# A change to a kernel

A Trainium2 kernel in raw Bass. Each change is traced through the code before it is run; then its result is given, and at the end why.

## The inputs

From the reference program:

~~~python
D_MODEL = 1024
BATCH = 1
SEQ = 512
DEPTH = 1
PLE_DIM = 256
HEAD_DIM = 64
MOBA_HEADS = 8
MOBA_BLOCK = 256
MOBA_TOPK = 3
MOBA_Q_CHUNK = 32
NSA_HEADS = 8
NSA_KV_GROUPS = 2
NSA_HPG = NSA_HEADS // NSA_KV_GROUPS
NSA_CMP_LEN = 32
NSA_CMP_STRIDE = 16
NSA_CMP_HIDDEN = 2 * HEAD_DIM
NSA_SEL_BLOCK = 64
NSA_SEL_TOPN = 16
NSA_WINDOW = 512
NSA_Q_CHUNK = 64
WIN_Q_BLOCK = 128
REL_BUCKETS = 32
REL_MAX_DIST = 128
N_ATTN_HEADS = MOBA_HEADS + NSA_HEADS
MOBA_WIDTH = MOBA_HEADS * HEAD_DIM
NSA_WIDTH = NSA_HEADS * HEAD_DIM
NSA_KV_WIDTH = NSA_KV_GROUPS * HEAD_DIM
NSA_GATE_COLS = 3 * NSA_HEADS
MERGE_COLS = 2 * D_MODEL
IN_SIZES = (MOBA_WIDTH, MOBA_WIDTH, MOBA_WIDTH, NSA_WIDTH) + (NSA_KV_WIDTH,) * 6 + (NSA_GATE_COLS, MERGE_COLS)
IN_COLS = 3 * MOBA_WIDTH + NSA_WIDTH + 6 * NSA_KV_WIDTH + NSA_GATE_COLS + MERGE_COLS
D_FF = 128 * (-(-8 * D_MODEL // (3 * 128)))
CONV_W = 3
RMS_EPS = 1e-6
SCALE = HEAD_DIM ** -0.5
kernel_name = 'hybrid_moba_nsa_convffn_ple'
~~~

The reference program's inputs, by name, type and shape:

~~~text
x: float32 [1, 512, 1024]
p: float32 [1, 1, 512, 256]
rel_bias: float32 [16, 32]
attn_norm: float32 [1, 1024]
w_in: float32 [1, 1024, 4888]
moba_q_gain: float32 [1, 64]
moba_k_gain: float32 [1, 64]
nsa_q_gain: float32 [1, 64]
nsa_k_gain: float32 [1, 3, 64]
cmp_pos_k: float32 [1, 32, 64]
cmp_w1_k: float32 [1, 2048, 128]
cmp_w2_k: float32 [1, 128, 64]
cmp_pos_v: float32 [1, 32, 64]
cmp_w1_v: float32 [1, 2048, 128]
cmp_w2_v: float32 [1, 128, 64]
w_br_moba: float32 [1, 512, 1024]
w_br_nsa: float32 [1, 512, 1024]
w_o: float32 [1, 1024, 1024]
ffn_norm: float32 [1, 1024]
w_up: float32 [1, 1024, 5632]
conv_w: float32 [1, 3, 5632]
conv_b: float32 [1, 5632]
w_down: float32 [1, 2816, 1024]
w_ple_gate: float32 [1, 1024, 1024]
w_ple: float32 [1, 256, 1024]
~~~

## The kernel

This version passes the check below. Parts that the changes do not touch are left out, as marked.

~~~python
import itertools
from contextlib import ExitStack
import numpy as np
import concourse.bass as bass
from concourse import mybir
ALU = mybir.AluOpType
ACT = mybir.ActivationFunctionType
F32 = mybir.dt.float32
F32R = mybir.dt.float32r
I32 = mybir.dt.int32
AX = mybir.AxisListType.X
P = 128
S, D, DH = 512, 1024, 64
NT, KT = S // P, D // P
# ... lines 15 to 20 left out
CW = 384
C_MQ, C_MK, C_NQ, C_KC, C_KS, C_NG, C_MG = 0, 512, 1536, 2048, 2304, 2816, 2840
NPAIR = 8
NGATE = 2 * D // P
EPS = 1e-6
BIG = 1e30
PITCH = 640
NREP = 16
# ... lines 29 to 52 left out
def layer(nc, A, out):
# ... lines 54 to 60 left out
    def ucols(w):
        return {0: 2 * P + 24, 6: 2 * P}.get(w, CW)
# ... lines 63 to 83 left out
    gate_end = {j: t for t, (j, kts) in GATE.items() if kts[-1] == KT - 1}
# ... lines 85 to 104 left out
        for half in range(2):
# ... lines 106 to 146 left out
    RING = 8
    TAIL = [(k, slice(0, S)) for k in range(7)] + [(7, slice(0, 256)), (7, slice(256, 512))]
    x_d = A["x"].rearrange("b (t p) d -> (b t) p d", p=P)
# ... lines 150 to 158 left out
    pl_d = A["w_ple"].rearrange("l (k p) n -> (l k) p n", p=P)
    w1_d = [A["cmp_w1_k"].rearrange("l (c p) h -> p (l c) h", p=P), A["cmp_w1_v"].rearrange("l (c p) h -> p (l c) h", p=P)]
    skew_d = nc.dram_tensor("skew", [16, NREP, PITCH], F32, kind="Internal").ap()
    gate_d = nc.dram_tensor("gates", [NGATE, P, S], F32, kind="Internal").ap()
    y_d = nc.dram_tensor("ys", [NPAIR, P, S], F32, kind="Internal").ap()
    pp_d = nc.dram_tensor("pps", [2 * NT, P, S], F32, kind="Internal").ap()
    with ExitStack() as ctx:
        def sem(n):
            return ctx.enter_context(nc.semaphore(n))
# ... lines 168 to 174 stand in the diff
        def r3(o, a, b, arena=R):
# ... lines 176 to 178 left out
        hTh, hTl = r3(0, KT, S), r3(4096, KT, S)
        Wh, Wl = r3(8192, KT, CW), r3(8192 + KT * CW, KT, CW)
        Gh = [r3(14336, KT, P), r3(7296, KT, P, AR)]
        Gl = [r3(15360, KT, P), r3(8320, KT, P, AR)]
# ... lines 183 to 188 stand in the diff
        KCh, KCl = r3(7168, 2, 32, AR), r3(7232, 2, 32, AR)
# ... lines 190 to 195 left out
        raw = f3(0, KT, CW)
# ... lines 197 to 199 left out
        xnat = f3(4096, NT, D)
        tcmp = f3(6144, 4, S)
        qkv = f3(8192, NT, CW)
# ... lines 203 to 206 left out
        gstage = F[:, 12288:12800]
# ... lines 208 to 211 left out
        rows = f3(9216, 3, P)
# ... lines 213 to 230 left out
        ident = F[:, 12800:12928]
        cst = F[:, 12928:13168]
        gsig = F[:, 13168:13264].rearrange("p (t c) -> p t c", t=NT)
        st = F[:, 13264:13392]
        rq = F[:, 13392:13408]
        ones = F[:, 13408:13536]
# ... lines 237 to 241 left out
        neg8 = st[:, 100:102]
# ... lines 243 to 248 stand in the diff
        x_in = [sem(f"x_in{i}") for i in range(NT)]
        const_in, rbt_in, w2c_in = sem("const_in"), sem("rbt_in"), sem("w2c_in")
        raw0_in = [sem("raw0_in0"), sem("raw0_in1")]
# ... lines 252 to 256 left out
        y_out, g_out = sem("y_out"), sem("g_out")
        y_in = sem("y_in")
# ... lines 259 to 265 stand in the diff
        hT_hi, hT_lo = sem("hT_hi"), sem("hT_lo")
        cst_done = sem("cst_done")
# ... lines 268 to 270 left out
        w_used, gate_filled = sem("w_used"), sem("gate_filled")
        dup_pool, dup_act = sem("dup_pool"), sem("dup_act")
        qkv_done = sem("qkv_done")
        sq_done, ss_done = sem("sq_done"), sem("ss_done")
        guess_done, root_done = sem("guess_done"), sem("root_done")
# ... lines 276 to 282 stand in the diff
        strip_c_clear, strip_c_done, ones_again = sem("strip_c_clear"), sem("strip_c_done"), sem("ones_again")
# ... lines 284 to 305 left out
        tok_sum, rdiag_done, bc_mm, bc_done = sem("tok_sum"), sem("rdiag_done"), sem("bc_mm"), sem("bc_done")
# ... lines 307 to 314 left out
        def wait_weights(eng, w, kt):
            if w == 0:
                eng.wait_ge(w0_lo, kt + 1)
            else:
                eng.wait_ge(w_lo[kt % 2], KT // 2 * (w - 1) + kt // 2 + 1)
# ... lines 320 to 326 stand in the diff
                    eng.wait_ge(w_used, (KT - 1) * (w - 1) + kt + 1)
                else:
                    eng.wait_ge(proj_filled, 4 * w)
        def proj_bank(w, tt):
            if w == 0:
                return (0, 1, 4, 5)[tt]
            if w in (3, 4, 5):
                return 7 * (tt % 2)
            return 6 if w <= 2 and tt % 2 and (w, tt) != (2, 3) else 0
# ... lines 336 to 343 left out
        def vec_bank(w, x):
# ... lines 345 to 352 stand in the diff
            return (n - 4) // 2, (0 if br == "slc" else 1)
# ... lines 354 to 379 left out
            return {"cmp": 0, "slc": 1, "win": 2}[br]
# ... lines 381 to 388 stand in the diff
                        wait_weights(sp, w - 1, kt)
                    if w <= 4:
                        n = w - 1
                        src = win[kt][:, 0:1536].rearrange("p (a c) -> p a c", a=3)[:, :, n * P:(n + 1) * P]
                        sp.dma_start(raw[:, kt, :].rearrange("p (a c) -> p a c", a=3), src).then_inc(raw_in[kt], 16)
                    else:
                        n = w - 5
                        if w == 6:
                            src = win[kt][:, C_NQ:C_NQ + 512].rearrange("p (a b c) -> p a b c", a=2, b=2)[:, :, 1, :]
                            sp.dma_start(raw[:, kt, 0:2 * P].rearrange("p (a c) -> p a c", a=2), src).then_inc(raw_in[kt], 16)
                        else:
                            sp.dma_start(raw[:, kt, 0:P], win[kt][:, C_NQ + n * P:C_NQ + (n + 1) * P]).then_inc(raw_in[kt], 16)
                            g = n // 2
                            src = win[kt][:, C_KS:C_KS + 512].rearrange("p (b v c) -> p v b c", b=2, v=2)
                            dst = raw[:, kt, P:P + 256].rearrange("p (v b c) -> p v b c", v=2, b=2)
                            for v in range(2):
                                sp.dma_start(dst[:, v], src[:, v, :, g * DH:(g + 1) * DH]).then_inc(raw_in[kt], 16)
            def load_strips(n):
                if n >= 2:
                    sp.wait_ge(biased, last_t[n - 2] + 1)
                for e in range(2):
                    h = 2 * n + e
                    src = bass.AP(tensor=skew_d.tensor, offset=h * NREP * PITCH + P - 1, ap=[[PITCH - P // NREP, NREP], [-1, P // NREP], [1, S]])
                    sp.dma_start(strip[:, n % 2, e, :], src).then_inc(strip_in[n % 2], 16)
            def load_gate_weights(j):
# ... lines 414 to 416 left out
                sp.dma_start(graw[:, :, :], A["w_in"].rearrange("l (k p) n -> p (l k) n", p=P)[
                    :, :, C_MG + j * P:C_MG + (j + 1) * P]).then_inc(graw_in, 16)
            def spill_gate(j):
                sp.wait_ge(gate_tanh, j + 1)
                sp.dma_start(gate_d[j], gstage).then_inc(g_out, 16)
# ... lines 422 to 436 stand in the diff
                    sp.wait_ge(w2_lo, c - RING + 1)
                dst = raw2[:, c % RING, :]
                n0, n1 = a * 512, (a + 1) * 512
                src = {"bra": lambda: brm[kt][:, n0:n1], "brb": lambda: brn[kt][:, n0:n1], "wo": lambda: wo_d[kt][:, n0:n1],
                       "ple": lambda: pl_d[kt][:, n0:n1], "dn": lambda: dn_d[kt][:, n0:n1], "pg": lambda: pg_d[kt][:, n0:n1],
                       "up": lambda: up_d[kt][:, :, a * 256:(a + 1) * 256]}[kind]()
# ... lines 443 to 459 stand in the diff
                width = part.shape[1]
                sp.dma_start(skew_d[:, :, c0:c0 + width], part.unsqueeze(1).broadcast_to([16, NREP, width])).then_inc(skew_out, 16)
            spill_gate(0)
            load_unit(2, range(KT))
# ... lines 464 to 550 left out
            for i, (k, cs) in enumerate(TAIL):
                sp.wait_ge(o_done, i + 1)
                ng, tt = k // 4, k % 4
                part = slice(ng * 512 + cs.start, ng * 512 + cs.stop)
# ... lines 555 to 559 left out
        def _(pool):
# ... lines 561 to 586 left out
            def split_chunk(c):
                pool.wait_ge(w2_hi, c + 1)
                pool.tensor_tensor(W2l[:, c % RING, :], raw2[:, c % RING, :], W2h[:, c % RING, :].bitcast(F32),
                                   ALU.subtract).then_inc(w2_lo, 1)
            def scale(t):
# ... lines 592 to 597 left out
                if s["br"] == "own":
                    pool.tensor_scalar(p_, p_, r, 1.0, ALU.mult, ALU.mult).then_inc(scaled, 1)
                else:
                    h = cat(s["br"]) * HN + 2 * (s["n"] - 4) + s["e"]
                    pool.tensor_scalar(p_, p_, r, gsig[:, s["i"], h:h + 1], ALU.mult, ALU.mult).then_inc(scaled, 1)
            def root(w, half, rounds):
# ... lines 604 to 607 left out
                for i in rounds:
                    done = 12 * number + 4 * i
                    pool.tensor_tensor(a, y, y, ALU.mult).then_inc(root_done, 1)
                    pool.wait_ge(root_done, done + 1)
                    pool.tensor_tensor(a, a, v, ALU.mult).then_inc(root_done, 1)
                    pool.wait_ge(root_done, done + 2)
                    pool.tensor_scalar(a, a, -0.5, 1.5, ALU.mult, ALU.add).then_inc(root_done, 1)
                    pool.wait_ge(root_done, done + 3)
# ... lines 616 to 622 stand in the diff
            split_gate(0)
            pool.wait_ge(rbt_in, 16)
            pool.wait_ge(pool_const, 9)
            for b, (lo, hi) in enumerate(bucket_edges()):
                ins = pool.tensor_scalar(rtab[:, S - hi:S - lo], rbt[:, b:b + 1].broadcast_to([16, hi - lo]), -1.0, None, ALU.mult)
            ins.then_inc(rtab_done, 1)
            pool.wait_ge(cst_done, 1)
            for tt in range(2):
                pool.wait_ge(qkv_done, tt + 1)
# ... lines 632 to 671 left out
            pool.memset(ones, 1.0).then_inc(ones_again, 1)
            for c in range(NC):
                if c >= 4:
                    if c == 4:
                        pool.wait_ge(gate_filled, NGATE)
                    if c < RING:
                        pool.wait_ge(yt_hi, 2 * (c - 4) + 1)
                        pool.tensor_tensor(yTl[:, 2 * (c - 4), :], ytmp[:, 2 * (c - 4), :], yTh[:, 2 * (c - 4), :].bitcast(F32),
                                           ALU.subtract).then_inc(yt_lo[0], 1)
# ... lines 681 to 683 left out
                for mg in range(1):
                    for m in range(4):
                        if mg == 0 and c == cidx[("wo", mg, KT - 1)] + 7:
# ... lines 687 to 690 left out
                            else:
                                pool.wait_ge(ssq_done, kt)
# ... lines 693 to 708 stand in the diff
                    act.wait_ge(gsig_tanh, 1)
                if w > 1:
# ... lines 711 to 717 stand in the diff
                    nc.scalar.activation(Wh[:, kt, 0:ucols(w)], raw[:, kt, 0:ucols(w)], ACT.Copy).then_inc(w_hi, 1)
            def squares_tile(w, tt):
                q = (w - 2) * NT + tt
                act.wait_ge(qkv_done, 4 * w + tt + 1)
# ... lines 722 to 725 left out
                nc.scalar.activation(sqt2[:, q % 2, 0:nvec(w) * DH], qkv[:, tt, 0:nvec(w) * DH], ACT.Square).then_inc(sq_done, 1)
            def squares(w):
                k = nvec(w)
                act.wait_ge(qkv_done, 4 * w + 4)
                act.wait_ge(cmp_hidden, 1)
                nc.scalar.activation(sq[:, :, 0:k * DH], qkv[:, :, 0:k * DH], ACT.Square).then_inc(sq_done, 1)
            def vec_high(x):
                act.wait_ge(vec_filled, vec_number(1, x))
                c = column(1, x)
                dst, g = (QQ[0][:, c, :], GQ) if c < 2 else (Kh[:, 0, c - 2, :], GQ + 1)
                nc.scalar.activation(dst, PS[:, vec_bank(1, x), :], ACT.Copy, scale=cst[:, g:g + 1]).then_inc(vec_hi, 1)
            def tile_high(w, tt):
# ... lines 738 to 741 left out
                for v0, v1, kind, sl, g in vec_groups(w):
                    dst = QQ[sl][:, :, q] if kind == "q" else Kh[:, sl, v0 - 2:v1 - 2, q]
                    ins = nc.scalar.activation(dst, PS[:, 1, P * v0:P * v1].rearrange("p (v c) -> p v c", v=v1 - v0), ACT.Copy, scale=cst[:, g:g + 1])
                ins.then_inc(vec_hi, 1)
            def exp(t):
                s = STEPS[t]
                act.wait_ge(biased, t + 1)
                if s["br"] == "cmp":
                    pc = prob[:, t % 4, :].rearrange("p (q c) -> p q c", q=NT)[:, :, 0:2 * 32]
                    nc.scalar.activation(pc, pc, ACT.Exp, scale=-1.0).then_inc(exped, 1)
                else:
                    nk = P * (s["i"] + 1)
                    nc.scalar.activation(prob[:, t % 4, 0:nk], prob[:, t % 4, 0:nk], ACT.Exp, bias=mneg[:, t % 4:t % 4 + 1],
                                         scale=-1.0, accum_out=rsum[:, t % 4:t % 4 + 1]).then_inc(exped, 1)
# ... lines 756 to 766 left out
            def take_probs(t):
# ... lines 768 to 772 left out
                if s["br"] == "cmp":
                    nc.scalar.activation(PT[:, u % 4, 0, :], PS[:, 4 + t % 2, :], ACT.Copy).then_inc(pt_done, 1)
                else:
# ... lines 776 to 785 stand in the diff
                nc.scalar.activation(Gh[j % 2], graw, ACT.Copy).then_inc(g_hi, 1)
            def split_chunk(c):
# ... lines 788 to 790 left out
                if c == 0:
# ... lines 792 to 815 stand in the diff
            take_gate(0)
# ... lines 817 to 831 left out
            act.wait_ge(pool_const, 9)
# ... lines 833 to 978 left out
        def _(dve):
# ... lines 980 to 996 left out
            def rsqrt(y, src, inv_n, wdt, parts=P):
                v, a = st[0:parts, 40:40 + wdt], st[0:parts, 60:60 + wdt]
                first_guess(y, v, a, src, inv_n)
                for _ in range(3):
                    newton(y, v, a)
            def w_high(w, kts):
                for kt in kts:
                    wait_unit(dve, w, kt)
                    nc.vector.tensor_copy(Wh[:, kt, 0:ucols(w)], raw[:, kt, 0:ucols(w)]).then_inc(w_hi, 1)
            def w_low(w, kts):
                c = ucols(w)
                for kt in kts:
                    if kt % 2 == 0:
                        dve.wait_ge(w_hi, KT * w + kt + 1)
                        nc.vector.tensor_tensor(Wl[:, kt, 0:c], raw[:, kt, 0:c], Wh[:, kt, 0:c].bitcast(F32), ALU.subtract).then_inc(w_lo[0], 1)
            def split_unit(w, kts):
                for k0 in kts[::2]:
                    w_high(w, range(k0, k0 + 2))
                    w_low(w, range(k0, k0 + 2))
            def gate_high(j):
                dve.wait_ge(graw_in, 16 * (j + 1))
                if j > 1:
                    dve.wait_ge(gate_filled, j - 1)
                nc.vector.tensor_copy(Gh[j % 2], graw).then_inc(g_hi, 1)
# ... lines 1021 to 1045 stand in the diff
                nc.vector.tensor_copy(tcmp[DH:P, x, 0:S - 1], PS[DH:P, vec_bank(0, x), 1:S]).then_inc(tcmp_b, 1)
# ... lines 1047 to 1052 stand in the diff
                k, q = nvec(w), (w - 2) * NT + tt
                dve.wait_ge(sq_done, q + 2)
                nc.vector.reduce_sum(ss[:, k * tt:k * (tt + 1)], sqt2[:, q % 2, 0:k * DH].rearrange("p (v c) -> p v c", v=k), AX).then_inc(ss_done, 1)
            def norm_first():
# ... lines 1057 to 1062 stand in the diff
                for half in range(2):
                    v = slice(half, 4, 2)
                    for a in range(2):
                        ins = nc.vector.tensor_tensor(qn[:, :, v, a * DH:(a + 1) * DH], i[:, :, v, :],
                                                      r[:, :, v].unsqueeze(3).broadcast_to([P, NT, 2, DH]), ALU.mult)
                    ins.then_inc(norm_done, 1)
            def guess(w, half):
                c = slice(8 * half, 8 * half + 8)
                dve.wait_ge(ss_done, NT * (w - 2) + 2 * half + 2)
                if w > 2:
                    dve.wait_ge(norm_done, norm_number(w - 1, 2 * half + 1))
                first_guess(rq[:, c], st[:, 40:56][:, c], st[:, 60:76][:, c], ss[:, c], 1.0 / DH, guess_done)
            def normalise(w, tt):
# ... lines 1076 to 1081 left out
                nc.vector.tensor_tensor(o, i, r, ALU.mult).then_inc(norm_done, 1)
# ... lines 1083 to 1091 left out
            def tile_low(w, tt):
                q = slice(P * tt, P * (tt + 1))
                dve.wait_ge(vec_hi, vec_number(w, tt) - 4)
                for v0, v1, kind, sl, g in vec_groups(w):
                    r0 = DH if kind == "q" else 0
                    hi = QQ[sl][r0:P, :, q] if kind == "q" else Kh[:, sl, v0 - 2:v1 - 2, q]
                    dst = hi if kind == "q" else Kl[:, sl, v0 - 2:v1 - 2, q]
# ... lines 1099 to 1101 left out
            def bias(t):
# ... lines 1103 to 1109 left out
                if s["br"] != "cmp":
                    nk = P * (i + 1)
                    nc.vector.tensor_tensor_reduce(out=prob[:, t % 4, 0:nk], in0=PS[:, 2 + t % 2, 0:nk], in1=strip[:, n % 2, e, S - nk:S],
                                                   scale=1.0, scalar=3e38, op0=ALU.add, op1=ALU.min,
                                                   accum_out=mneg[:, t % 4:t % 4 + 1]).then_inc(biased, 1)
# ... lines 1115 to 1160 left out
            for g in range(2):
                ins = nc.vector.scalar_tensor_tensor(out=KCl[:, g, 0:NCMP], in0=PS[:, cmp_bank["turned"], 32 * g:32 * g + NCMP], scalar=cst[:, GQ + 3:GQ + 4],
                                                     in1=KCh[:, g, 0:NCMP].bitcast(F32), op0=ALU.mult, op1=ALU.subtract)
# ... lines 1164 to 1168 left out
            for t in range(T + LAG):
                n, k, w = (STEPS[t]["n"], STEPS[t]["k"], STEPS[t]["n"] + 2) if t < T else (NPAIR, 0, 0)
                if t < T:
# ... lines 1172 to 1177 stand in the diff
                    tile_low(*TURN[t - 1])
# ... lines 1179 to 1184 left out
                for j, end in gate_end.items():
# ... lines 1186 to 1189 left out
                if T - 2 <= t < T + 1:
                    m = 2 * (t - T + 2) + 1
                    dve.wait_ge(yt_hi, m + 1)
                    nc.vector.tensor_tensor(yTl[:, m, :], ytmp[:, m, :], yTh[:, m, :].bitcast(F32), ALU.subtract).then_inc(yt_lo[1], 1)
# ... lines 1194 to 1201 left out
            nc.vector.tensor_tensor(yTl[:, 7, :], PS[:, 6, :], yTh[:, 7, :].bitcast(F32), ALU.subtract).then_inc(y_evac, 1)
# ... lines 1203 to 1273 left out
            for mg in range(2):
                for m in range(4):
                    i = 4 * mg + m
                    dve.wait_ge(chunk_done, cidx[("dn", mg, NF - 1)] + 1)
                    nc.vector.tensor_tensor(x1T[:, i, :], PS[:, 4 * mg + m, :], x1T[:, i, :], ALU.add).then_inc(x2_done, 1)
                for kt in range(4 * mg, 4 * mg + 4):
                    dve.wait_ge(x2_hi, kt + 1)
                    nc.vector.tensor_tensor(h2l[:, kt, :], x1T[:, kt, :], h2h[:, kt, :].bitcast(F32), ALU.subtract).then_inc(x2_lo, 1)
# ... lines 1282 to 1284 left out
            for i, (k, cs) in enumerate(TAIL):
# ... lines 1286 to 1288 left out
                nc.vector.scalar_tensor_tensor(out=thb[:, k % 4, cs], in0=thb[:, k % 4, cs], scalar=1.0, in1=ppb[:, k % 4, cs],
                                               op0=ALU.add, op1=ALU.mult).then_inc(th_mul, 1)
# ... lines 1291 to 1293 left out
                nc.vector.tensor_tensor(o, o, thb[:, k % 4, cs], ALU.add).then_inc(o_done, 1)
        @block.tensor
        def _(pe):
# ... lines 1297 to 1300 left out
            def turn_consts():
                pe.wait_ge(const_in, 16 * 11)
# ... lines 1303 to 1317 stand in the diff
                    before = 4 * w + tt - (1 if w > 5 or (w, tt) in ((2, 3), (3, 0)) else 2)
# ... lines 1319 to 1328 stand in the diff
                        ins.then_inc(w_used, 1)
# ... lines 1330 to 1346 left out
            def turn_tile(w, tt):
                pe.wait_ge(vec_lo, vec_number(w, tt) - 5)
                pe.wait_ge(norm_done, norm_number(w, tt))
                for v in range(4):
                    ins = nc.tensor.transpose(PS[:, 1, P * v:P * (v + 1)], qn[:, tt, v, :], ident)
                ins.then_inc(vec_filled, 1)
            def gate(j, kts=range(KT)):
# ... lines 1354 to 1360 stand in the diff
                        pe.wait_ge(qkv_done, 4 * j + 4)
                for kt in kts:
                    if kt == 4:
                        pe.wait_ge(g_lo[1], j + 1)
                    ins = three(PS[:, 7, :], Gh[j % 2][:, kt, :], Gl[j % 2][:, kt, :], hTh[:, kt, :], hTl[:, kt, :], kt == 0, kt == KT - 1)
                if kts[-1] == KT - 1:
                    ins.then_inc(gate_filled, 1)
# ... lines 1368 to 1374 stand in the diff
                    ins = nc.tensor.matmul(PS[:, cmp_bank["hidden"] + kv, 0:62].rearrange("p (g n) -> p g n", g=2), wt, o[:, :, c, :],
                                           start=(c == 0), stop=(c == 15))
                ins.then_inc(cmp_hidden, 1)
# ... lines 1378 to 1384 stand in the diff
                        ins = nc.tensor.matmul(PS[0:NCMP, cmp_bank["out"], o:o + DH], hid[:, 62 * kv + 31 * g:62 * kv + 31 * (g + 1)], w2c[:, kv, :],
                                               start=True, stop=True)
                ins.then_inc(cmp_out, 1)
            def turn_compressed_keys():
                pe.wait_ge(kcn_done, 1)
                for g in range(2):
                    ins = nc.tensor.transpose(PS[:, cmp_bank["turned"], 32 * g:32 * g + NCMP], kcn[0:NCMP, g, :], ident[0:NCMP, 0:NCMP])
                ins.then_inc(cmp_turned, 1)
            def scores(t):
# ... lines 1394 to 1410 left out
                else:
                    ks, ke = kslot(n, e, s["br"])
# ... lines 1413 to 1435 left out
            def values(t):
# ... lines 1437 to 1441 left out
                if opening:
                    pe.wait_ge(v_done, min(n + 1, 5) if n < 6 else 6)
                    if n == 0:
                        pe.wait_ge(qkv_done, 4 * 2 + 2)
# ... lines 1446 to 1455 left out
                ins.then_inc(pv_done, 1)
# ... lines 1457 to 1469 stand in the diff
                                        kt == 0, kt == KT - 1)
                            if kt == KT - 1:
# ... lines 1472 to 1484 stand in the diff
                if tt == 3:
# ... lines 1486 to 1523 left out
            def turn_p():
                pe.wait_ge(p_in, 16 * NT)
                pe.wait_ge(brB_done, 8)
                for k in range(2):
                    for tt in range(NT):
                        ins = nc.tensor.transpose(PS[:, 6 + k, P * tt:P * (tt + 1)], p_nat[:, 2 * tt + k, :], ident)
                    ins.then_inc(p_tr, 1)
            def token_sums():
# ... lines 1532 to 1534 left out
                for tt in range(NT):
                    nc.tensor.matmul(PS[:, 4, tt:tt + 1], sumsq[:, P * tt:P * (tt + 1)], ones[:, 0:1], start=True, stop=False)
# ... lines 1537 to 1543 stand in the diff
            def turn_x2(half):
                pe.wait_ge(x2_done, 4 * half + 4)
                for tt in range(NT):
                    for kt in range(4):
                        ins = nc.tensor.transpose(PS[:, 4 * half + tt, P * kt:P * (kt + 1)], x1T[:, 4 * half + kt, P * tt:P * (tt + 1)], ident)
                    ins.then_inc(x2_tr, 1)
            for c in range(NC):
# ... lines 1551 to 1572 left out
                if kind == "bra":
                    pe.wait_ge(yt_lo[kt % 2], kt // 2 + 1)
# ... lines 1575 to 1581 stand in the diff
                elif kind == "brb":
# ... lines 1583 to 1681 left out
~~~

## The check

Each version is built for the chip and then run in the instruction-level simulator with its race detector on. The run must end, and the outputs must be finite and agree with the reference within bounds. A version can fail by a data race, a semaphore race, a deadlock, NaN or inf, wrong values, a read of memory that it has not written, or a refusal by the build. The simulator fills memory that was never written with NaN and refuses most reads of bytes that still belong to an earlier tile.

## Change 1, to the kernel above

~~~diff
--- before.py
+++ after.py
@@ -168,7 +168,7 @@
         R = ctx.enter_context(nc.sbuf_tensor("split_arena", [P, 16384], F32R))
         F = ctx.enter_context(nc.sbuf_tensor("plain_arena", [P, 14280], F32))
         with ExitStack() as attention:
-            AF = attention.enter_context(nc.sbuf_tensor("attention_plain", [P, 10496], F32))
+            AF = attention.enter_context(nc.sbuf_tensor("attention_plain", [P, 11008], F32))
             AR = attention.enter_context(nc.sbuf_tensor("attention_split", [P, 9344], F32R))
         L = ctx.enter_context(nc.sbuf_tensor("late_arena", [P, 22528], F32R))
         PS = ctx.enter_context(nc.psum_tensor("banks", [P, 8, 512], F32))
@@ -183,6 +183,9 @@
         PT = AF[:, 0:8192].rearrange("p (u j q) -> p u j q", u=4, j=NT)
         V = AF[:, 8192:10240].rearrange("p (s t c) -> p s t c", s=4, t=NT)
         VC = AF[:, 10240:10496].rearrange("p (g c) -> p g c", g=2)
+        rstd_row = AF[:, 10496:11008]
+        square_out = AF[:, 0:4096].rearrange("p (t c) -> p t c", t=NT)
+        rstd_diag = AF[:, 4096:4608]
         QQ = [r3(o, 2, S, AR) for o in (0, 1024, 2048)]
         Kh = AR[:, 3072:5120].rearrange("p (s e q) -> p s e q", s=2, e=2)
         Kl = AR[:, 5120:7168].rearrange("p (s e q) -> p s e q", s=2, e=2)
@@ -243,6 +246,7 @@
         mneg, rsum = st[:, 0:4], st[:, 4:8]
         rsum_c, mneg_c = st[:, 104:112], st[:, 112:120]
         ssx = st[:, 16:20]
+        rstd = st[:, 80:84]
         ss = st[:, 20:36]
         s_k = st[:, 36:38]
         CONVB, POSK, POSV, GQ, CONVW = 16, 60, 76, 92, 98
@@ -259,7 +263,7 @@
         pool_const = sem("pool_const")
         rtab_done = sem("rtab_done")
         x_sq = sem("x_sq")
-        h_nat = sem("h_nat")
+        rstd_done, rstd_spread, rstd_row_done = sem("rstd_done"), sem("rstd_spread"), sem("rstd_row_done")
         proj_filled, vec_filled = sem("proj_filled"), sem("vec_filled")
         cst_turned, x_turned = sem("cst_turned"), sem("x_turned")
         cmp_hidden, cmp_out, cmp_turned = sem("cmp_hidden"), sem("cmp_out"), sem("cmp_turned")
@@ -276,7 +280,7 @@
         norm_done = sem("norm_done")
         vec_hi, vec_lo = sem("vec_hi"), sem("vec_lo")
         v_done = sem("v_done")
-        gate_tanh = sem("gate_tanh")
+        gate_scaled, gate_tanh = sem("gate_scaled"), sem("gate_tanh")
         gsig_tanh = sem("gsig_tanh")
         tcmp_a, tcmp_b = sem("tcmp_a"), sem("tcmp_b")
         bp_done = sem("bp_done")
@@ -320,7 +324,6 @@
         def wait_unit(eng, w, kt):
             if w == 0:
                 eng.wait_ge(raw0_in[kt // 4], 32)
-                eng.wait_ge(x_sq, NT)
             else:
                 eng.wait_ge(raw_in[kt], 16 * sum(udmas(v) for v in range(w + 1)))
                 if kt < KT - 1:
@@ -345,8 +348,10 @@
             return 4 if w <= 1 and x % 2 else 1
         def vec_number(w, x):
             return vec_base[w] + x + 1
-        def turn_bank(kt):
-            return 2 + kt % 6
+        def turned_part(half, kt):
+            k = 8 * half + kt
+            b = 2 + k // 2 % 6
+            return PS[:, b, 256 * (k % 2):256 * (k % 2) + 256]
         def kslot(n, e, br):
             if n < 4:
                 return n % 2, e
@@ -381,8 +386,15 @@
         block = ctx.enter_context(nc.Block())
         @block.sync
         def _(sp):
-            for tt in range(NT):
-                sp.dma_start(xnat[:, tt, :], x_d[tt]).then_inc(x_in[tt], 16)
+            wk = A["w_in"].rearrange("l (k p) n -> p (l k) n", p=P)
+            for half in range(2):
+                for tt in range(2 * half, 2 * half + 2):
+                    sp.dma_start(xnat[:, tt, :], x_d[tt]).then_inc(x_in[tt], 16)
+                if half == 0:
+                    for part in range(2):
+                        ks = slice(4 * part, 4 * part + 4)
+                        sp.dma_start(raw[:, ks, 0:256], wk[:, ks, C_KC:C_KC + 256]).then_inc(raw0_in[part], 16)
+                        sp.dma_start(raw[:, ks, 256:280], wk[:, ks, C_NG:C_NG + 24]).then_inc(raw0_in[part], 16)
             def load_unit(w, kts):
                 for kt in kts:
                     if w > 0:
@@ -422,15 +434,6 @@
             def spill_y(n):
                 sp.wait_ge(y_evac, n + 1)
                 sp.dma_start(y_d[n], ystage).then_inc(y_out, 16)
-            cw = A["conv_w"].rearrange("l w (r c) -> (l w r) c", c=P)
-            blocks = [(rows[0:8, 0, :], A["attn_norm"].rearrange("l (r c) -> (l r) c", c=P)),
-                      (rows[8:16, 0, :], A["ffn_norm"].rearrange("l (r c) -> (l r) c", c=P)),
-                      (rows[CONVB:CONVB + 44, 0, :], A["conv_b"].rearrange("l (r c) -> (l r) c", c=P)),
-                      (rows[POSK:POSK + 16, 0, :], A["cmp_pos_k"].rearrange("l (r a) c -> (l r) (a c)", a=2)),
-                      (rows[POSV:POSV + 16, 0, :], A["cmp_pos_v"].rearrange("l (r a) c -> (l r) (a c)", a=2)),
-                      (rows[:, 1, :], cw[0:P, :]), (rows[0:4, 2, :], cw[P:P + 4, :])]
-            for dst, src in blocks:
-                sp.dma_start(dst, src).then_inc(const_in, 16)
             def load_chunk(c):
                 kind, a, kt = CHUNKS[c]
                 if c >= RING:
@@ -443,17 +446,13 @@
                 if kind == "up":
                     dst = dst.rearrange("p (h c) -> p h c", h=2)
                 sp.dma_start(dst, src).then_inc(raw2_in[c % RING], 16)
-            wk = A["w_in"].rearrange("l (k p) n -> p (l k) n", p=P)
-            for half in range(2):
-                ks = slice(4 * half, 4 * half + 4)
-                sp.dma_start(raw[:, ks, 0:256], wk[:, ks, C_KC:C_KC + 256]).then_inc(raw0_in[half], 16)
-                sp.dma_start(raw[:, ks, 256:280], wk[:, ks, C_NG:C_NG + 24]).then_inc(raw0_in[half], 16)
             load_gate_weights(0)
             for v, nm in enumerate(("cmp_w2_k", "cmp_w2_v")):
                 sp.dma_start(w2c[:, v, :], A[nm].rearrange("l k n -> (l k) n")).then_inc(w2c_in, 16)
-            sp.wait_ge(x_turned, KT)
+            load_unit(1, range(KT))
+            sp.wait_ge(x_turned, 2 * KT)
+            sp.wait_ge(x_sq, NT)
             sp.dma_start(w1k, w1_d[0]).then_inc(w1k_in, 16)
-            load_unit(1, range(KT))
             load_gate_weights(1)
             sp.wait_ge(rtab_done, 1)
             for c0, part in ((0, rtab), (S, masked)):
@@ -616,7 +615,6 @@
                     pool.tensor_tensor(y, y, a, ALU.mult).then_inc(root_done, 1)
                     if i < 2:
                         pool.wait_ge(root_done, done + 4)
-            pool.wait_ge(h_nat, 2 * NT)
             for kt in range(KT):
                 pool.wait_ge(w_hi, kt + 1)
                 pool.tensor_tensor(Wl[:, kt, 0:ucols(0)], raw[:, kt, 0:ucols(0)], Wh[:, kt, 0:ucols(0)].bitcast(F32), ALU.subtract).then_inc(w0_lo, 1)
@@ -693,16 +691,27 @@
                                 pool.tensor_tensor(sumsq, sumsq, sqt[:, kt % 2, :], ALU.add).then_inc(ssq_done, 1)
         @block.scalar
         def _(act):
+            cw = A["conv_w"].rearrange("l w (r c) -> (l w r) c", c=P)
+            blocks = [(rows[0:8, 0, :], A["attn_norm"].rearrange("l (r c) -> (l r) c", c=P)),
+                      (rows[8:16, 0, :], A["ffn_norm"].rearrange("l (r c) -> (l r) c", c=P)),
+                      (rows[CONVB:CONVB + 44, 0, :], A["conv_b"].rearrange("l (r c) -> (l r) c", c=P)),
+                      (rows[POSK:POSK + 16, 0, :], A["cmp_pos_k"].rearrange("l (r a) c -> (l r) (a c)", a=2)),
+                      (rows[POSV:POSV + 16, 0, :], A["cmp_pos_v"].rearrange("l (r a) c -> (l r) (a c)", a=2)),
+                      (rows[:, 1, :], cw[0:P, :]), (rows[0:4, 2, :], cw[P:P + 4, :])]
+            for dst, src in blocks:
+                act.dma_start(dst, src).then_inc(const_in, 16)
             for r0, n, src in ((GQ, 1, A["moba_q_gain"]), (GQ + 1, 1, A["moba_k_gain"]), (GQ + 2, 1, A["nsa_q_gain"]),
                                (GQ + 3, 3, A["nsa_k_gain"].rearrange("l b c -> (l b) c"))):
                 act.dma_start(rows[r0:r0 + n, 0, :].rearrange("r (a c) -> r a c", a=2),
                               src.unsqueeze(1).broadcast_to([n, 2, DH])).then_inc(const_in, 16)
             act.dma_start(rbt, A["rel_bias"]).then_inc(rbt_in, 16)
-            for tt in (0, 1, 3):
+            def square_x(tt):
                 act.wait_ge(x_in[tt], 16)
-                nc.scalar.activation(R[:, 8192 + tt * D:8192 + (tt + 1) * D], xnat[:, tt, :], ACT.Square, accum_out=ssx[:, tt:tt + 1]).then_inc(x_sq, 1)
+                nc.scalar.activation(square_out[:, tt, :], xnat[:, tt, :], ACT.Square, accum_out=ssx[:, tt:tt + 1]).then_inc(x_sq, 1)
             def take_proj(w, tt):
                 act.wait_ge(proj_filled, 4 * w + tt + 1)
+                if w == 0:
+                    act.wait_ge(rstd_done, 1)
                 if w == 1:
                     act.wait_ge(dup_pool, 1)
                     act.wait_ge(dup_act, 1)
@@ -711,7 +720,7 @@
                     act.wait_ge(norm_done, 2 if w == 2 else norm_number(w - 1, tt))
                     if w < 7 and tt == 0:
                         act.wait_ge(v_done, w - 1)
-                nc.scalar.activation(qkv[:, tt, 0:ucols(w)], PS[:, proj_bank(w, tt), 0:ucols(w)], ACT.Copy).then_inc(qkv_done, 1)
+                nc.scalar.activation(qkv[:, tt, 0:ucols(w)], PS[:, proj_bank(w, tt), 0:ucols(w)], ACT.Copy, scale=rstd[:, tt:tt + 1]).then_inc(qkv_done, 1)
             def w_high(w, kts):
                 for kt in kts:
                     wait_unit(act, w, kt)
@@ -776,10 +785,8 @@
                     nc.scalar.activation(PT[:, u % 4, 0:i + 1, P * i:P * (i + 1)],
                                          PS[:, 4 + t % 2, 0:P * (i + 1)].rearrange("p (j q) -> p j q", j=i + 1), ACT.Copy).then_inc(pt_done, 1)
             def take_gate(j):
-                act.wait_ge(gate_filled, j + 1)
-                if j > 0:
-                    act.wait_ge(g_out, 16 * j)
-                nc.scalar.activation(gstage, PS[:, 7, :], ACT.Tanh, scale=0.5).then_inc(gate_tanh, 1)
+                act.wait_ge(gate_scaled, j + 1)
+                nc.scalar.activation(gstage, gstage, ACT.Tanh, scale=0.5).then_inc(gate_tanh, 1)
             def gate_high(j):
                 act.wait_ge(graw_in, 16 * (j + 1))
                 act.wait_ge(gate_filled, j - 1)
@@ -792,24 +799,38 @@
                     act.wait_ge(proj_filled, 4 * W_UNITS)
                     act.wait_ge(vec_filled, vec_number(W_UNITS - 1, 3))
                 nc.scalar.activation(W2h[:, c % RING, :], raw2[:, c % RING, :], ACT.Copy).then_inc(w2_hi, 1)
-            w_high(0, range(KT))
+            def h_high(half, kt):
+                act.wait_ge(x_turned, KT * half + kt // 2 * 2 + 2)
+                nc.scalar.activation(hTh[:, kt, 256 * half:256 * half + 256], turned_part(half, kt), ACT.Copy, scale=cst[:, kt:kt + 1]).then_inc(hT_hi, 1)
             act.wait_ge(cst_turned, 3)
             nc.scalar.activation(cst[:, 0:CONVW + P + 4], PS[:, 0, 0:CONVW + P + 4], ACT.Copy).then_inc(cst_done, 1)
+            square_x(0)
             act.wait_ge(cst_done, 1)
+            for kt in range(4):
+                h_high(0, kt)
+            for k in (0, 2):
+                w_high(0, range(k, k + 2))
+                h_high(0, k + 4)
+                h_high(0, k + 5)
+            w_high(0, range(4, KT))
+            square_x(2)
             for kt in range(KT):
-                act.wait_ge(x_turned, kt + 1)
-                nc.scalar.activation(hTh[:, kt, :], PS[:, turn_bank(kt), :], ACT.Copy, scale=cst[:, kt:kt + 1]).then_inc(hT_hi, 1)
+                h_high(1, kt)
             for tt in range(NT):
                 if tt >= 2:
                     act.wait_ge(proj_filled, tt + 1)
+                    act.wait_ge(rstd_done, 1)
                     for a in range(2):
                         ins = nc.scalar.activation(qn[:, tt, :, a * DH:(a + 1) * DH],
-                                                   PS[:, proj_bank(0, tt), 0:256].rearrange("p (v c) -> p v c", v=4), ACT.Copy)
+                                                   PS[:, proj_bank(0, tt), 0:256].rearrange("p (v c) -> p v c", v=4), ACT.Copy,
+                                                   scale=rstd[:, tt:tt + 1])
                     if tt == 3:
                         ins.then_inc(dup_act, 1)
                 take_proj(0, tt)
             act.wait_ge(qkv_done, 4)
             nc.scalar.activation(gsig, qkv[:, :, 256:280], ACT.Tanh, scale=0.5).then_inc(gsig_tanh, 1)
+            act.wait_ge(rstd_spread, 1)
+            nc.scalar.activation(rstd_row, PS[:, 6, :], ACT.Copy).then_inc(rstd_row_done, 1)
             for x in range(4):
                 act.wait_ge(vec_filled, x + 1)
                 nc.scalar.activation(tcmp[0:DH, x, :], PS[0:DH, vec_bank(0, x), :], ACT.Copy).then_inc(tcmp_a, 1)
@@ -1021,25 +1042,38 @@
             def gate_low(j):
                 dve.wait_ge(g_hi, j + 1)
                 nc.vector.tensor_tensor(Gl[j % 2][:, 0:4, :], graw[:, 0:4, :], Gh[j % 2][:, 0:4, :].bitcast(F32), ALU.subtract).then_inc(g_lo[0], 1)
-            dve.wait_ge(x_in[2], 16)
-            nc.vector.tensor_tensor_reduce(out=R[:, 8192 + 2 * D:8192 + 3 * D], in0=xnat[:, 2, :], in1=xnat[:, 2, :], scale=1.0, scalar=0.0,
-                                           op0=ALU.mult, op1=ALU.add, accum_out=ssx[:, 2:3]).then_inc(x_sq, 1)
+            def square_x(tt):
+                dve.wait_ge(x_in[tt], 16)
+                nc.vector.tensor_tensor_reduce(out=square_out[:, tt, :], in0=xnat[:, tt, :], in1=xnat[:, tt, :], scale=1.0, scalar=0.0,
+                                               op0=ALU.mult, op1=ALU.add, accum_out=ssx[:, tt:tt + 1]).then_inc(x_sq, 1)
+            def h_low(half):
+                for kt in range(KT):
+                    q = slice(256 * half, 256 * half + 256)
+                    dve.wait_ge(hT_hi, KT * half + kt // 2 * 2 + 2)
+                    nc.vector.scalar_tensor_tensor(out=hTl[:, kt, q], in0=turned_part(half, kt), scalar=cst[:, kt:kt + 1],
+                                                   in1=hTh[:, kt, q].bitcast(F32), op0=ALU.mult, op1=ALU.subtract).then_inc(hT_lo, 1)
+            def gate_scale(j):
+                dve.wait_ge(gate_filled, j + 1)
+                if j > 0:
+                    dve.wait_ge(g_out, 16 * j)
+                nc.vector.tensor_tensor(gstage, PS[:, 7, :], rstd_row, ALU.mult).then_inc(gate_scaled, 1)
+            square_x(1)
+            dve.wait_ge(cst_done, 1)
+            h_low(0)
+            square_x(3)
+            h_low(1)
+            gate_high(0)
+            gate_low(0)
             dve.wait_ge(x_sq, NT)
-            rsqrt(st[:, 80:84], ssx, 1.0 / D, 4)
-            for half in range(2):
-                for tt in range(NT):
-                    part = xnat[:, tt, half * 512:(half + 1) * 512]
-                    nc.vector.tensor_scalar(part, part, st[:, 80 + tt:81 + tt], None, ALU.mult).then_inc(h_nat, 1)
-            dve.wait_ge(cst_done, 1)
+            rsqrt(rstd, ssx, 1.0 / D, 4)
             dve.wait_ge(pool_const, 4)
-            for kt in range(KT):
-                dve.wait_ge(hT_hi, kt + 1)
-                nc.vector.scalar_tensor_tensor(out=hTl[:, kt, :], in0=PS[:, turn_bank(kt), :], scalar=cst[:, kt:kt + 1],
-                                               in1=hTh[:, kt, :].bitcast(F32), op0=ALU.mult, op1=ALU.subtract).then_inc(hT_lo, 1)
+            for tt in range(NT):
+                ins = nc.vector.tensor_scalar(rstd_diag[:, tt * P:(tt + 1) * P], ident, rstd[:, tt:tt + 1], None, ALU.mult)
+                if tt == 0:
+                    ins.then_inc(rstd_done, 1)
+            ins.then_inc(rdiag_done, 1)
             for c in (GQ, GQ + 2):
                 link(nc.vector.tensor_scalar(cst[:, c:c + 1], cst[:, c:c + 1], -(DH ** -0.5), None, ALU.mult))
-            gate_high(0)
-            gate_low(0)
             split_unit(1, range(KT))
             for x in range(4):
                 dve.wait_ge(tcmp_a, x + 1)
@@ -1047,6 +1081,8 @@
             dve.wait_ge(gsig_tanh, 1)
             link(nc.vector.tensor_scalar(gsig, gsig, 0.5, 0.5, ALU.mult, ALU.add))
             nc.vector.memset(gsig[0:CMP_LEN - 1, 0, 0:HN], 0.0)
+            dve.wait_ge(rstd_row_done, 1)
+            gate_scale(0)
             gate_high(1)
             gate_low(1)
             def sums(w, tt):
@@ -1057,6 +1093,7 @@
                 dve.wait_ge(sq_done, 1)
                 link(nc.vector.reduce_sum(ss.rearrange("p (t v) -> p t v", t=NT), sq.rearrange("p t (v c) -> p t v c", v=4), AX))
                 rsqrt(rq[:, 0:16], ss, 1.0 / DH, 16)
+                gate_scale(1)
                 dve.wait_ge(cmp_hidden, 2)
                 r = rq[:, 0:16].rearrange("p (t v) -> p t v", t=NT)
                 i = qkv[:, :, 0:2 * P].rearrange("p t (v c) -> p t v c", v=4)
@@ -1172,6 +1209,9 @@
                     bias(t)
                 if 1 <= t <= T:
                     invert(t - 1)
+                for j, end in gate_end.items():
+                    if t == end + 1:
+                        gate_scale(j)
                 for done in proj_end(t):
                     sums(*done)
                 if t - 1 in TURN:
@@ -1303,15 +1343,21 @@
                 pe.wait_ge(pool_const, 4)
                 for k, (o0, nr) in enumerate(((0, CONVW), (CONVW, P), (CONVW + P, 4))):
                     nc.tensor.transpose(PS[:, 0, o0:o0 + nr], rows[0:nr, k, :], ident[0:nr, 0:nr]).then_inc(cst_turned, 1)
-            def turn_input(kt):
-                if kt == 0:
-                    pe.wait_ge(pool_const, 4)
-                if kt >= 6:
-                    pe.wait_ge(hT_lo, kt - 5)
+            def turn_input(tt):
+                half = tt // 2
+                pe.wait_ge(x_in[tt], 16)
+                for kt in range(KT):
+                    if half and kt >= 4:
+                        pe.wait_ge(hT_lo, kt // 2 * 2 - 2)
+                    ins = nc.tensor.transpose(turned_part(half, kt)[:, P * (tt % 2):P * (tt % 2 + 1)], xnat[:, tt, P * kt:P * (kt + 1)], ident)
+                    if tt % 2:
+                        ins.then_inc(x_turned, 1)
+            def spread_rstd():
+                pe.wait_ge(rdiag_done, 1)
+                pe.wait_ge(hT_lo, KT + 4)
                 for tt in range(NT):
-                    pe.wait_ge(h_nat, NT * (kt // 4) + tt + 1)
-                    ins = nc.tensor.transpose(PS[:, turn_bank(kt), P * tt:P * (tt + 1)], xnat[:, tt, P * kt:P * (kt + 1)], ident)
-                ins.then_inc(x_turned, 1)
+                    ins = nc.tensor.matmul(PS[:, 6, P * tt:P * (tt + 1)], ones, rstd_diag[:, P * tt:P * (tt + 1)], start=True, stop=True)
+                ins.then_inc(rstd_spread, 1)
             def project(w, tt, kts=range(KT)):
                 c = ucols(w)
                 if kts[0] == 0:
@@ -1319,10 +1365,9 @@
                     if before >= 0:
                         pe.wait_ge(qkv_done, before + 1)
                     if w in (3, 4, 5) and tt == 1:
-                        pe.wait_ge(gate_tanh, w)
+                        pe.wait_ge(gate_scaled, w)
                 for kt in kts:
                     wait_weights(pe, w, kt)
-                    pe.wait_ge(hT_lo, kt + 1)
                     t_ = slice(P * tt, P * (tt + 1))
                     ins = three(PS[:, proj_bank(w, tt), 0:c], hTh[:, kt, t_], hTl[:, kt, t_], Wh[:, kt, 0:c], Wl[:, kt, 0:c], kt == 0, kt == KT - 1)
                     if tt == NT - 1 and kt < KT - 1:
@@ -1354,7 +1399,7 @@
                 if kts[0] == 0:
                     pe.wait_ge(g_lo[0], j + 1)
                     if j:
-                        pe.wait_ge(gate_tanh, j)
+                        pe.wait_ge(gate_scaled, j)
                     if j == 2:
                         pe.wait_ge(vc_done, 1)
                     if j in (3, 4, 5):
@@ -1368,7 +1413,7 @@
             def compress(kv):
                 pe.wait_ge(w1k_in, 16 * (kv + 1))
                 pe.wait_ge(bp_done, kv + 1)
-                pe.wait_ge(hT_lo, KT)
+                pe.wait_ge(hT_lo, 2 * KT)
                 o = bp[:, kv, 0:992].rearrange("p (g l n) -> p g l n", g=2, l=16)
                 for c in range(16):
                     wt = w1k[:, c, :]
@@ -1378,7 +1423,7 @@
             def compress_out():
                 pe.wait_ge(hid_done, 2)
                 pe.wait_ge(w2c_in, 32)
-                pe.wait_ge(gate_tanh, 2)
+                pe.wait_ge(gate_scaled, 2)
                 for kv in range(2):
                     for g in range(2):
                         o = (2 * kv + g) * DH
@@ -1457,13 +1502,16 @@
             def warm(count):
                 pe.wait_ge(pool_const, 4)
                 for _ in range(count):
-                    nc.tensor.matmul(PS[:, 7, 0:P], ones, ones, start=True, stop=True)
+                    nc.tensor.matmul(PS[:, 1, 0:P], ones, ones, start=True, stop=True)
             def project_first():
                 pe.wait_ge(cst_done, 1)
                 for pair in ((0, 1), (2, 3)):
                     for kt in range(KT):
+                        if pair[0] == 0 and kt == 6:
+                            turn_input(2)
+                            turn_input(3)
                         wait_weights(pe, 0, kt)
-                        pe.wait_ge(hT_lo, kt + 1)
+                        pe.wait_ge(hT_lo, KT * (pair[0] // 2) + kt + 1)
                         for tt in pair:
                             t_ = slice(P * tt, P * (tt + 1))
                             ins = three(PS[:, proj_bank(0, tt), 0:ucols(0)], hTh[:, kt, t_], hTl[:, kt, t_], Wh[:, kt, 0:ucols(0)], Wl[:, kt, 0:ucols(0)],
@@ -1472,13 +1520,14 @@
                                 ins.then_inc(proj_filled, 1)
                         if pair[1] == NT - 1 and kt < KT - 1:
                             ins.then_inc(w_used, 1)
-            warm(20)
+            warm(12)
             turn_consts()
-            warm(16)
-            for kt in range(KT):
-                turn_input(kt)
+            turn_input(0)
+            turn_input(1)
+            warm(8)
             project_first()
             gate(0)
+            spread_rstd()
             for x in range(4):
                 turn_vector(0, x)
             for tt in range(NT):
@@ -1537,7 +1586,7 @@
                     ins = nc.tensor.matmul(PS[:, 4, tt:tt + 1], sqt[:, 3, P * tt:P * (tt + 1)], ones[:, 0:1], start=False, stop=True)
                 ins.then_inc(tok_sum, 1)
             def spread():
-                pe.wait_ge(rdiag_done, 1)
+                pe.wait_ge(rdiag_done, 2)
                 for tt in range(NT):
                     ins = nc.tensor.matmul(PS[:, 4, P * tt:P * (tt + 1)], ones, rdiag[:, P * tt:P * (tt + 1)], start=True, stop=True)
                 ins.then_inc(bc_mm, 1)
@@ -1575,7 +1624,7 @@
                     act_h, act_l = yTh[:, kt, :], yTl[:, kt, :]
                     b0 = 0
                     if a == 0 and kt == 0:
-                        pe.wait_ge(gate_tanh, NGATE)
+                        pe.wait_ge(gate_scaled, NGATE)
                         pe.wait_ge(biased, T)
                     if a == 1 and kt == 0:
                         pe.wait_ge(brA_done, 4)
~~~

### Trace

1. Hunks in diff order.
- AF grows from 10496 to 11008 columns. New views: `rstd_row` (AF 10496:11008), `square_out` (AF 0:4096), `rstd_diag` (AF 4096:4608), `rstd` = `st[:, 80:84]`.
- Semaphores: `h_nat` goes; `rstd_done`, `rstd_spread`, `rstd_row_done` and `gate_scaled` come.
- `wait_unit` drops `x_sq`. `turn_bank` becomes `turned_part(half, kt)`.
- SP: x and raw unit 0 interleaved, constants moved to the ACT queue, `load_unit(1)` ahead of w1k, waits on `x_turned` 16 and `x_sq` 4.
- Pool drops `h_nat`.
- ACT: `square_x`, scaled `take_proj`, in-place tanh on `gstage`, `h_high`, `rstd_row` copy.
- DVE: `square_x`, `h_low`, `gate_scale`, `rstd_diag`, and `gate_scale` calls in norm_first and the step loop.
- PE: `turn_input` by token tile, `spread_rstd`, warm-up on bank 1, `gate_tanh` waits become `gate_scaled`, `rdiag_done` 2.

2. Space. R is 65536 bytes and F 57120, together 122656. AF + AR is now 44032 + 37376 = 81408. L is opened after the attention stack closes and takes 90112, so the peak is 122656 + 90112 = 212768. The Trainium skill's SBUF page gives about 208 KiB usable, 212992. The peak is set by L and unchanged. AR moves 512 columns relative to L, to L columns 11008:20352. The L views are left out, so their overlap with AR cannot be judged.

3. PSUM banks of the turned input. Half 0, kt 0..7: k//2 = 0..3, banks 2, 3, 4, 5. Half 1: k//2 = 4..7, banks 6, 7, 2, 3. Does the reuse of banks 2 and 3 meet a reader? PE waits `hT_lo` at `kt // 2 * 2 - 2`: kt 4,5 need 2 (half 0 kt 0,1, bank 2), kt 6,7 need 4 (bank 3). Each `h_low` itself waited on `hT_hi` for the bank's two parts, so both readers are finished. Closed.

4. Do ACT and DVE read one bank together? `h_low` waits for `KT * half + kt // 2 * 2 + 2`; kt=0 needs 2, kt=7 of half 1 needs 16. ACT issues `hT_hi` in the order half 0 kt 0..7, then half 1, so the count matches. While DVE reads half 0 banks 2..5, ACT moves on to other banks; its half 1 read of bank 2 follows PE's rewrite, which followed DVE. PE and ACT: `h_high` waits for both parts of the bank, and `x_turned` rises only on odd tt, after the even tile's transposes. Closed.

5. Projection banks 0, 1, 4, 5. Bank 0 held the constants; `pe.wait_ge(cst_done, 1)` covers them. Bank 1 is only warm-up output of PE itself. Pair (2,3) opens banks 4 and 5 after `hT_lo >= 9`, past all eight of half 0. Gate 0 in bank 7 follows pair (2,3) kt=7, where `hT_lo >= 16`. The transposes inserted at kt 6 touch banks 6, 7, 2, 3, so the open groups in banks 0 and 1 keep their bits.

6. Does the start deadlock? PE kt 0..5 of pair (0,1) needs `w0_lo` 6 and `hT_lo` 6. ACT does h_high 0..3, w_high 0,1, h_high 4,5, w_high 2,3, h_high 6,7, w_high 4..7, none needing half 1. DVE's h_low(0) needs only `hT_hi` 8, and pool needs only `w_hi`. PE then turns tiles 2 and 3 at kt 6, ACT does h_high(1), and DVE h_low(1) reaches 16. `gate_high(0)` and pool's gate split follow. The loop is free.

7. `w_hi` is raised by ACT for unit 0 and by DVE for unit 1. Could DVE's increment satisfy a pool wait of unit 0? DVE kt=0 of unit 1 waits `w_used` 1, raised in pair (2,3), after pair (0,1) waited `w0_lo` 8, which needed all eight `w_hi`. Ordered. The dropped `x_sq` wait guarded squares at R 8192, now in AF; Wh has no such writer left.

8. xnat is no longer changed in place. w1k waits on `x_turned` 16 and `x_sq` 4, all readers. `tcmp` (F 6144:8192) lies over xnat tiles 2 and 3. Is DVE's square of tile 3 finished before ACT writes there? ACT's `take_proj(0, ...)` waits `rstd_done`, raised after DVE's own `x_sq >= NT`. Closed. `rows` under qkv tiles 2 and 3 was read by PE before `cst_done`. Constants: 7 + 4 DMAs on ACT give the 11 that PE awaits.

9. `rstd`: `rstd_done` rides on the first diagonal op, which follows `rsqrt`. That op reads `rstd` as its scalar, a same-engine read-after-write. The removed code read the same columns right after the same `rsqrt`; whether the last Newton op links is in left-out lines. Columns 80:84 must now live until unit 7. Printed users of `st` are 0:8, 16:38, 40:56, 60:76, 100:102 and 104:120, none overlapping; views left out cannot be tested.

10. `spread_rstd` writes bank 6 after `rdiag_done` 1 and `hT_lo` 12, which frees bank 6 (half 1 kt 0,1). The product ones-transposed times diag puts rstd[token] in each row: the right layout. Next writer of bank 6 is project(1,1), which waits `qkv_done` 4, met before ACT copies `rstd_row`. Is this a collision? Between them PE runs `turn_vector(0, x)` on banks 1, 4, 1, 4. Reuse of bank 1 at x=2 has to follow the evacuation of x=0, whose ACT copy comes after the `rstd_row` copy on a strict FIFO queue. The exact wait of `turn_vector` is left out; DVE's `tcmp_b` copy of the same bank needs `tcmp_a`, so a correct evacuation wait covers it. Closed as far as the lines go. `ones` is rewritten later under `ones_again`; the lines that first overwrite it are left out.

11. Algebra. qkv gets rstd as ACT scale; the qn copies for tiles 2, 3 get it directly, and 0, 1 come from qkv. Gates get `rstd_row`. Every printed consumer is scaled once.

12. Gate staging. `gate_scale(j)` waits `gate_filled` j+1 and `g_out` 16j, so neither PSUM nor `gstage` is taken early; ACT waits `gate_scaled`, SP waits `gate_tanh`. PE frees bank 7 on `gate_scaled`, its only reader being DVE. Operands: one PSUM input, one SBUF input, legal.

13. Cycle through `gate_scale(1)` in norm_first? It needs gate 1 on PE and spill 0 on SP. Spill 0 needs tanh 0, needing `gate_scale(0)`, which DVE did earlier. `compress_out` already needed gate 1. In the loop DVE at `end + 1` first does bias(t), then scales; PE filled the gate at `end`. A PE wait on `gate_scaled` placed before scores(end+1) would lock, but the issue order is left out and no printed line shows it.

14. `rdiag_done` now rises twice and `spread` waits for 2. The first rise is before DVE's late one, so the count is exact.

15. Nothing printed fails. The riskiest access is the `rstd_row` copy from bank 6 against project(1,1), closed by ACT's order before the `tcmp_a` copies that free banks 1 and 4. Remaining doubt is in left-out aliases of AF, `ones`, `st` and the L views. The forecast is a pass.

Verdict before the run: it passes the check (chance of passing: 76 in 100).

### Result

The version passed the check. It also gave the right result on a Trainium2 chip.

## Why change 1 passed

A near version failed with a data race:

~~~text
PsumBankConflict: PSUM bank conflict (core 0): Activation READ(banks) and the earlier PE WRITE(banks) both use PSUM bank 2, partitions 0-31, and nothing orders them: the earlier instruction is PE instruction #25 and engine Activation is only synchronized with PE instructions through #24.
Prior Instruction I-5651 :  PE Matmult out=[dt.float32@banks_set+1408:[[4096, 128], [1, 128]]] in=[dt.float32@plain_arena_set+12800:[[14280, 128], [1, 128]], dt.float32@plain_arena_set+5248:[[14280, 128], [1, 128]]] start_tensor_calc=True stop_tensor_calc=True is_transpose=True tile_size=(128, 128) tile_position=(0, 0)  update:S[x_turned]++1
[cut]
~~~

From that version to this one:

~~~diff
--- before.py
+++ after.py
@@ -801,6 +801,5 @@
                 nc.scalar.activation(W2h[:, c % RING, :], raw2[:, c % RING, :], ACT.Copy).then_inc(w2_hi, 1)
             def h_high(half, kt):
-                k = KT * half + kt
-                act.wait_ge(x_turned, k + 1)
+                act.wait_ge(x_turned, KT * half + kt // 2 * 2 + 2)
                 nc.scalar.activation(hTh[:, kt, 256 * half:256 * half + 256], turned_part(half, kt), ACT.Copy, scale=cst[:, kt:kt + 1]).then_inc(hT_hi, 1)
             act.wait_ge(cst_turned, 3)
@@ -808,10 +807,11 @@
             square_x(0)
             act.wait_ge(cst_done, 1)
-            for kt in range(3):
+            for kt in range(4):
                 h_high(0, kt)
-            for kt in range(KT):
-                w_high(0, range(kt, kt + 1))
-                if kt + 3 < KT:
-                    h_high(0, kt + 3)
+            for k in (0, 2):
+                w_high(0, range(k, k + 2))
+                h_high(0, k + 4)
+                h_high(0, k + 5)
+            w_high(0, range(4, KT))
             square_x(2)
             for kt in range(KT):
@@ -1050,5 +1050,5 @@
                 for kt in range(KT):
                     q = slice(256 * half, 256 * half + 256)
-                    dve.wait_ge(hT_hi, KT * half + kt + 1)
+                    dve.wait_ge(hT_hi, KT * half + kt // 2 * 2 + 2)
                     nc.vector.scalar_tensor_tensor(out=hTl[:, kt, q], in0=turned_part(half, kt), scalar=cst[:, kt:kt + 1],
                                                    in1=hTh[:, kt, q].bitcast(F32), op0=ALU.mult, op1=ALU.subtract).then_inc(hT_lo, 1)
@@ -1349,5 +1349,5 @@
                 for kt in range(KT):
                     if half and kt >= 4:
-                        pe.wait_ge(hT_lo, kt - 3)
+                        pe.wait_ge(hT_lo, kt // 2 * 2 - 2)
                     ins = nc.tensor.transpose(turned_part(half, kt)[:, P * (tt % 2):P * (tt % 2 + 1)], xnat[:, tt, P * kt:P * (kt + 1)], ident)
                     if tt % 2:
~~~

The change packs two 256-column parts into each PSUM bank through `b = 2 + k // 2 % 6`, so parts kt and kt+1 share a bank when kt is even. The rule, in the message and on the PSUM page, is that two engines must not be on one bank and quadrant unordered, even at disjoint columns.

The near version waited per part: `act.wait_ge(x_turned, k + 1)`. Its message fits. PE output column 1408 lies in bank 2 (1024 to 1535) at offset 384, and input column 5248 is 4096 + 1024 + 128, so this is tile 1, kt 1. ACT is synchronized only through #24, the kt 0 transpose just before it, so the ACT read is `h_high(0, 0)`, released by that transpose while the kt 1 transpose could still be writing that bank.

Now `act.wait_ge(x_turned, KT * half + kt // 2 * 2 + 2)` holds ACT until both parts are written. The same rounding on `hT_hi` keeps DVE off until ACT has read both. `pe.wait_ge(hT_lo, kt // 2 * 2 - 2)` keeps PE from rewriting banks 2 and 3 until both parts are read. The old form of the `hT_hi` wait, `kt + 1`, leaves a similar opening; no message names it. The near version on a chip is not run; the page reports collisions there as errors with wrong data.

The trace in hindsight. The forecast was right. Steps 3 and 4 decided it: they derive the shared banks, the waits 2 and 4 before banks 2 and 3 are reused, and the pairwise `x_turned` and `hT_hi` counts. Step 15 ranked the `rstd_row` copy as riskiest instead, though the near run broke at step 4's place.

Step 12 says of bank 7 "its only reader being DVE". That holds for gate results; for w 3, 4 and 5 `proj_bank` puts tiles 1 and 3 there and ACT reads them, with `qkv_done` and `gate_scaled` waits between.

Steps 2, 9, 10 and 13 rested partly on left-out lines: L aliases, the last Newton link, the waits of `turn_vector`, and the PE step order. The pass settles these for the simulator, and the chip run gave right results.

To carry over. When a change packs two parts into one PSUM bank, check that every producer and consumer wait on either part covers the whole bank: writer to first reader, first reader to second, and last reader to the next writer.
